# A change to a kernel

A Trainium2 kernel in Tile for eight cores. Each change is traced through the code before it is run; then its result is given, and at the end why.

## The inputs

From the reference program:

~~~python
D_MODEL = 1024
BATCH = 1
SEQ = 256
DEPTH = 1
GRID_W = 64
CTX_LEN = 256
N_MOD = 6
EPS = 1e-6
HGRN_HEADS = 8
HGRN_DK = 128
HGRN_DV = 128
HGRN_W = HGRN_HEADS * HGRN_DK
HGRN_CHUNK = 64
ATT_HEADS = 8
ATT_KV_HEADS = 2
ATT_GROUPS = ATT_HEADS // ATT_KV_HEADS
HEAD_DIM = 128
ATT_W = ATT_HEADS * HEAD_DIM
KV_W = ATT_KV_HEADS * HEAD_DIM
ROPE_AXIS_DIM = HEAD_DIM // 2
ROPE_THETA = 10000.0
Q_BLOCK = 128
N_BRANCH = 2
N_EXPERTS = 32
TOP_K = 4
D_EXPERT = 1024
SWIGLU_LIMIT = 7.0
SWIGLU_ALPHA = 1.702
IN_SIZES = (HGRN_W, HGRN_W, HGRN_W, HGRN_W, HGRN_W, ATT_W, KV_W, KV_W, D_MODEL, D_MODEL)
IN_COLS = sum(IN_SIZES)
kernel_name = "hybrid_hgrn2_gqa_moe_dit_layer"
_drawn_inputs = setup_float32
def setup_float32(seed: int = 0) -> dict:
    key = jax.random.key(0)
    ks = jax.random.split(key, 24)
    f32 = jnp.float32
    D = D_MODEL
    def nrm(k, shape, scale):
        return jax.random.normal(k, shape, f32) * scale
    return {
        "x": nrm(ks[0], (BATCH, SEQ, D), 1.0),
        "c": nrm(ks[1], (BATCH, D), 1.0),
        "ctx": nrm(ks[2], (BATCH, CTX_LEN, D), 1.0),
        "c_ctx": nrm(ks[3], (D,), 1.0),
        "w_mod": nrm(ks[4], (DEPTH, D, N_MOD * D), 0.5 * D ** -0.5),
        "b_mod": nrm(ks[5], (DEPTH, N_MOD * D), 0.02),
        "norm_g": 1.0 + nrm(ks[6], (DEPTH, 4, D), 0.05),
        "w_in": nrm(ks[7], (DEPTH, D, IN_COLS), D ** -0.5),
        "hgrn_lb": nrm(ks[8], (2, DEPTH + 1, HGRN_W), 0.1) + jnp.arange(DEPTH + 1, dtype=f32)[None, :, None],
        "hgrn_norm_g": 1.0 + nrm(ks[9], (DEPTH, HGRN_DV), 0.05),
        "qk_norm_g": 1.0 + nrm(ks[10], (DEPTH, 2, HEAD_DIM), 0.05),
        "w_branch": nrm(ks[11], (DEPTH, N_BRANCH, HGRN_W, D), HGRN_W ** -0.5),
        "w_out": nrm(ks[12], (DEPTH, D, D), D ** -0.5),
        "router_w": nrm(ks[13], (DEPTH, D, N_EXPERTS), D ** -0.5),
        "router_b": nrm(ks[14], (DEPTH, N_EXPERTS), 0.01),
        "w_up": nrm(ks[15], (DEPTH, N_EXPERTS, D, 2 * D_EXPERT), D ** -0.5),
        "b_up": nrm(ks[16], (DEPTH, N_EXPERTS, 2 * D_EXPERT), 0.02),
        "w_down": nrm(ks[17], (DEPTH, N_EXPERTS, D_EXPERT, D), D_EXPERT ** -0.5),
        "b_down": nrm(ks[18], (DEPTH, N_EXPERTS, D), 0.02),
    }
def setup_float32(seed=0):
    import zlib
    import numpy as np
    out = dict(_drawn_inputs(seed))
    spreads = {}
    factors = {'qk_norm_g': 4.889, 'router_b': 2.841, 'b_up': 8.0, 'b_down': 8.0}
    for name, (base, spread) in spreads.items():
        noise = np.random.default_rng([zlib.crc32(name.encode()), seed]).standard_normal(out[name].shape)
        drawn = base * np.exp(spread * noise) if base else spread * noise
        out[name] = __import__('jax').numpy.asarray(drawn.astype(out[name].dtype))
    for name, factor in factors.items():
        out[name] = (out[name] * factor).astype(out[name].dtype)
    return out
def setup_inputs():
    return {k: jnp.asarray(v).astype(jnp.bfloat16) for k, v in setup_float32(0).items()}
~~~

## The kernel

This version passes the check below. Parts that the changes do not touch are left out, as marked.

~~~python
from contextlib import ExitStack
import numpy as np
import ml_dtypes
from concourse import mybir, bass
A = mybir.ActivationFunctionType
O = mybir.AluOpType
AX = mybir.AxisListType
BF = mybir.dt.bfloat16
F32 = mybir.dt.float32
I32 = mybir.dt.int32
G8 = [list(range(8))]
ALL = ("core_a", "core_b", "hbm")
CAP = 88
N1, N2, N3 = 22, 6, 10
OVB = (256 - CAP) // 2
def input_shard_spec():
    return {
        "hgrn_lb": (None, None, ALL),
        "w_branch": (None, None, None, ALL),
        "w_out": (None, ALL, None),
        "w_up": (None, ALL, None, None),
        "b_up": (None, ALL, None),
        "w_down": (None, ALL, None, None),
    }
def _consts():
    p = np.arange(128)
    ident = np.eye(128)
    iota = np.tile(np.arange(128), (128, 1))
    triu = (p[:, None] < p[None, :]).astype(np.float64)
    R = np.zeros((128, 128))
# ... lines 31 to 49 left out
def kernel(tc, ins, outs):
    nc = tc.nc
    V, S, PE, PO, SY = nc.vector, nc.scalar, nc.tensor, nc.gpsimd, nc.sync
# ... lines 53 to 58 left out
        def __init__(self, eng):
            self.eng = eng
        def __getattr__(self, name):
            f = getattr(self.eng, name)
            return lambda *a, **k: tc.keep_in_program_order(f(*a, **k))
    VP, SP_, PEP = Pinned(V), Pinned(S), Pinned(PE)
    chain = []
    pace = [3]
    def bulk(out_ap, in_ap, depth=None):
        d = tc.keep_in_program_order(SY.dma_start(out=out_ap, in_=in_ap))
        depth = depth or pace[0]
        if len(chain) >= depth:
            tc.add_manual_dep(
                d.ins, chain[-depth].ins.name,
                mybir.DependencyInfo(mybir.DependencyClass.Sync, mybir.DependencyReason.DATA),
                reason="pace",
            )
        chain.append(d)
        return d
    def bc(ap, shape):
        return ap.to_broadcast(shape)
    with tc.sbuf_pool(name="per", bufs=1, side="left") as per, tc.sbuf_pool(name="ew01", bufs=1, side="left") as ew01, ExitStack() as esL:
        unit = [None] * 8
        for i in range(5):
            unit[i] = ew01.tile([128, 8192], BF, name=f"un{i}")
        UP = [(0, 1), (3, 4), (6, 7), (1, 2)]
        DN = [2, 5, 0, 3]
        def wup(e, k, mt):
            t = unit[UP[e][k // 4]]
            return t[:, (k % 4) * 2048 + mt * 128 : (k % 4) * 2048 + (mt + 1) * 128]
        def wdn(e, j, h):
            return unit[DN[e]][:, j * 1024 + h * 512 : j * 1024 + (h + 1) * 512]
# ... lines 91 to 111 left out
        def issue(n, after=None):
            for i in range(n):
                f, o_, i_ = next(chunk_it)
                d = f(o_, i_)
                if i == 0 and after is not None:
                    tc.add_manual_dep(
                        d.ins, after.ins.name,
                        mybir.DependencyInfo(mybir.DependencyClass.Sync, mybir.DependencyReason.DATA),
                        reason="hold",
                    )
        cb = per.tile([128, 512], BF, name="cb")
        ident, iota, triu, rotT = cb[:, 0:128], cb[:, 128:256], cb[:, 256:384], cb[:, 384:512]
        ones = per.tile([128, 128], BF, name="ones")
        V.memset(ones[:], 1.0)
        cst = per.tile([128, 2], F32, name="cst")
# ... lines 127 to 129 left out
        pT = per.tile([128, 87], F32, name="pT")
        bupT = per.tile([128, 64], F32, name="bupT")
        mg1 = per.tile([128, 8], F32, name="mg1")
        sc2 = per.tile([128, 8], F32, name="sc2")
        sh2 = per.tile([128, 8], F32, name="sh2")
        mg5 = per.tile([128, 8], F32, name="mg5")
        rw = per.tile([128, 8, 32], BF, name="rw")
        rb = per.tile([1, 32], BF, name="rb")
        bdn = per.tile([32, 1024], BF, name="bdn")
        xTr = per.tile([128, 8, 32], BF, name="xTr")
        x1 = per.tile([128, 8, 32], F32, name="x1")
        bdT = per.tile([128, 256], BF, name="bdT")
        tok = per.tile([128, 8, 256], BF, name="tok")
        x1row = per.tile([128, 256], F32, name="x1row")
        cwl = per.tile([128, 8], F32, name="cwl")
        def rstd_of(pool, o_ap, ssq_ap, n, shape, nm, tag=None):
            l = pool.tile(shape, F32, name=nm, tag=tag or nm)
            S.activation(l[:], ssq_ap, A.Ln, scale=1.0 / n, bias=eps[0 : shape[0], :])
            S.activation(o_ap, l[:], A.Exp, scale=-0.5)
        with tc.sbuf_pool(name="mix", bufs=1, side="right") as mp, ExitStack() as es2, ExitStack() as es1, tc.psum_pool(name="ps", bufs=1) as pp:
            p2 = es2.enter_context(tc.sbuf_pool(name="p2", bufs=1, side="right"))
            p1 = es1.enter_context(tc.sbuf_pool(name="p1", bufs=1, side="right"))
            NB = {"h": 3, "a": 2, "c": 3}
            def bank(shape, dt=F32, name="bk", tag="c"):
                return pp.tile(shape, dt, name=name, tag=tag, bufs=NB[tag])
            wsrc0 = p1.tile([128, 512], BF, name="wsrc")
            wsrc = wsrc0
            V.memset(wsrc0[:], 0.0)
            def warm(n, tag="c", bk=None):
                t = (bk or bank)([128, 512], name="warm", tag=tag)
                for i in range(n):
                    PEP.matmul(t[:], wsrc[:, 0:128], wsrc[:], start=True, stop=True)
            cc2 = mp.tile([128, 2, 8], BF, name="cc2")
# ... lines 163 to 165 left out
            xr = [p1.tile([128, 1024], BF, name=f"xr{b}") for b in range(4)]
            wma = p1.tile([128, 8, 256], BF, name="wma")
            PO.dma_start(out=cb[:], in_=bfc_d[:, :])
            for b in range(4):
                bulk(xr[b][:], (ctx if b < 2 else x)[(b % 2) * 128 : (b % 2) * 128 + 128, :])
                if b == 1:
                    pid = SY.partition_id()
                    kvh = pid // 4
                    bulk(wma[:], wm[:, :, bass.ds(pid * 256, 256)])
            prow = mp.tile([87, 128], BF, name="prow")
# ... lines 176 to 181 left out
            def load_w(nm, off, tile_=None, lo=0):
                t = tile_ if tile_ is not None else p2.tile([128, 8, 128], BF, name=nm)
                bulk(t[:, :, lo : lo + 128], wi3[:, :, bass.ds(off, 128)])
                return t
            wmb = p2.tile([128, 8, 512], BF, name="wmb")
            wff = load_w("wff", 2048 + pid * 128)
            wfb = load_w("wfb", 3072 + pid * 128)
            wv = p2.tile([128, 8, 256], BF, name="wv")
# ... lines 190 to 195 left out
            wgt = p2.tile([128, 8, 256], BF, name="wgt")
            load_w("wgt", 6656 + pid * 128, wgt, 0)
            load_w("wgt", 7680 + pid * 128, wgt, 128)
            fct = mp.tile([128, 128], F32, name="fct")
            S.dma_start(out=fct[:], in_=fc_d[:, :])
            msk = mp.tile([128, 128], I32, name="msk")
# ... lines 202 to 204 left out
            wbr = mp.tile([128, 2, 8, 128], BF, name="wbr")
            for h in range(2):
                bulk(wbr[:, h], ins["w_branch"][0, h].rearrange("(p k) n -> p k n", k=8))
            wout = mp.tile([128, 1024], BF, name="wout")
            bulk(wout[:], ins["w_out"][0], 6)
            pace[0] = 6
            xrow = mp.tile([32, 1024], BF, name="xrow")
# ... lines 212 to 214 left out
            brow = mp.tile([64, 128], BF, name="brow")
# ... lines 216 to 223 left out
            cs = mp.tile([128, 2, 8], F32, name="cs")
# ... lines 225 to 228 left out
            sT = mp.tile([128, 8, 2], BF, name="sT")
# ... lines 230 to 234 left out
            ma = mp.tile([128, 4], F32, name="ma")
            V.tensor_copy(ma[:], pm[:].rearrange("p j s -> p (j s)"))
            mA = mp.tile([128, 8, 4], F32, name="mA")
            with tc.collective(replica_groups=G8, shared_outs=[mA[:]], sems=1) as cc:
                (recv,) = cc.sems
                inc = cc.remote_dma_broadcast_einops(mA[:], ma[:], remote_sem=recv, repeat="R p f -> S p R f")
                cc.wait_inc(recv, inc, acquire=[mA[:]])
            warm(8)
            pps = bank([128, 87], BF, name="pps")
# ... lines 244 to 246 left out
            ssq = mp.tile([128, 4], F32, name="ssq")
            rs = mp.tile([128, 4], F32, name="rs")
            rl = mp.tile([128, 4], F32, name="rl")
            dhi = p1.tile([128, 4, 128], BF, name="dhi")
            dlo = p1.tile([128, 4, 128], BF, name="dlo")
            ssh = mp.tile([128, 2], F32, name="ssh")
            for b in range(4):
                jk = p1.tile([128, 1024], BF, name="jk", tag="jk", bufs=2)
# ... lines 255 to 270 left out
            sh0 = mp.tile([128, 8, 2], F32, name="sh0")
            sc0 = mp.tile([128, 8, 2], F32, name="sc0")
# ... lines 273 to 275 left out
            u = p2.tile([128, 8, 512], BF, name="u")
            uf = p1.tile([128, 8, 512], F32, name="uf")
            ul = p1.tile([128, 8, 512], BF, name="ul")
# ... lines 279 to 292 left out
            g2T = mp.tile([128, 2], F32, name="g2T")
            lbr = pT[:, 80:84].rearrange("p (d l) -> p d l", l=2)
            dlt = mp.tile([128, 2], F32, name="dlt")
# ... lines 296 to 306 left out
            vtok = mp.tile([128, 4, 256], BF, name="vtok")
            pvs = []
            def vproj(b2):
                pv = bank([128, 2, 256], name="pv")
                pvs.append(pv)
                for bb in range(2):
                    b = 2 * b2 + bb
                    for k in range(8):
                        PEP.matmul(pv[:, bb, :], u[:, k, b * 128 : (b + 1) * 128], wv[:, k, :], start=k == 0, stop=k == 7)
# ... lines 316 to 327 left out
            gk = p3.tile([128, 2, 512], F32, name="gk")
            kk_ = p3.tile([128, 2, 512], BF, name="kk")
            SB = 260
            cumL = p3.tile([128, 660], F32, name="cumL")
            cumC = p3.tile([128, 660], F32, name="cumC")
            onesf = p3.tile([128, 256], F32, name="onesf")
# ... lines 334 to 337 left out
            ge = [p3.tile([128, 512], F32, name=f"ge{d}") for d in range(2)]
            gl = [p3.tile([128, 512], F32, name=f"gl{d}") for d in range(2)]
            QE16 = p3.tile([128, 2, 256], BF, name="QE16")
            KE16 = p3.tile([128, 2, 256], BF, name="KE16")
            PO.memset(QE16[:], 0.0)
            PO.memset(KE16[:], 0.0)
            sel = p3.tile([128, 2, 2, 32], F32, name="sel")
            PO.memset(sel[:], 0.0)
            rotf = p3.tile([128, 128], F32, name="rotf")
            PO.tensor_copy(rotf[:], rotT)
            cosT = p3.tile([128, 4, 64], F32, name="cosT")
            sinT = p3.tile([128, 4, 64], F32, name="sinT")
# ... lines 350 to 367 left out
            qT = mp.tile([128, 256], BF, name="qT")
# ... lines 369 to 374 left out
            def expo(h, eng):
                W = 2 * h
                nb = 256 // W
                ref = cumL[:, h - 1 : h - 1 + 2 * (SB + 1)].rearrange("p (d x) -> p d x", d=2)[:, :, 0:256].rearrange("p d (n w) -> p d n w", w=W)[:, :, :, 0:1]
                D = p3.tile([128, 2, nb, W], F32, name=f"D{h}", tag="D", bufs=3)
                eng.tensor_tensor(D[:], latv.rearrange("p d (n w) -> p d n w", w=W), bc(ref, [128, 2, nb, W]), O.subtract)
                Dt[h] = D
            expo(64, PO)
            expo(32, PO)
            nr = p3.tile([128, 2], F32, name="nr")
            VP.tensor_scalar_mul(nr[:, 0:1], cumL[:, 127:128], -1.0)
            VP.tensor_scalar_mul(nr[:, 1:2], cumL[:, SB + 128 : SB + 129], -1.0)
            dC = p3.tile([128, 2, 256], BF, name="dC")
            SP_.activation(dC[:, 0, :], cumC[:, 0:256], A.Exp, scale=-1.0, bias=cumC[:, 255:256])
            SP_.activation(dC[:, 1, :], cumC[:, SB : SB + 256], A.Exp)
            kd = p3.tile([128, 2, 256], BF, name="kd")
            qk2 = p3.tile([128, 768], BF, name="qk2")
            qg = p3.tile([128, 768], F32, name="qg")
# ... lines 393 to 409 left out
            E128 = p3.tile([128, 2, 256], BF, name="E128", tag="E", bufs=3)
# ... lines 411 to 414 left out
            kdT = p3.tile([128, 4, 128], BF, name="kdT")
# ... lines 416 to 420 left out
            rqk = p3.tile([128, 768], F32, name="rqk")
# ... lines 422 to 426 left out
            rs_ = p3.tile([128, 2, 256], F32, name="rs_")
# ... lines 428 to 436 left out
            dL = p3.tile([128, 2, 256], BF, name="dL")
            qd = p3.tile([128, 2, 256], BF, name="qd")
            def levels(h):
                E_ = p3.tile([128, 2, 256 // (2 * h), 2 * h], BF, name=f"E{h}", tag="E", bufs=3)
                D = Dt[h]
                SP_.activation(E_[:, :, :, h:], D[:, :, :, h:], A.Exp)
                SP_.activation(E_[:, :, :, 0:h], D[:, :, :, 0:h], A.Exp, scale=-1.0)
                return E_
            def sig_a(e, in_ap):
                SP_.activation(e, in_ap, A.Exp, scale=-1.0)
            def sig_b(o_ap, e):
                SP_.activation(e, e, A.Ln, bias=one)
                SP_.activation(o_ap, e, A.Exp, scale=-1.0)
            att = bank([128, 2, 256], name="att", tag="h")
            QE, KE = {}, {}
            def prods(h, Ef):
                QE[h] = p3.tile([128, 2, 256], BF, name=f"QE{h}", tag="QE", bufs=2)
                KE[h] = p3.tile([128, 2, 256], BF, name=f"KE{h}", tag="KE", bufs=2)
                VP.tensor_tensor(QE[h][:], Ef, qb2, O.mult)
                VP.tensor_tensor(KE[h][:], Ef, kl, O.mult)
            def cross(h):
                W = 2 * h
                for n in range(256 // W):
                    base = n * W
                    b, p0 = base // 128, base % 128
                    PEP.matmul(att[p0 : p0 + h, b, base + h : base + W], KE[h][:, 0, base : base + h], QE[h][:, 0, base + h : base + W], start=True, stop=True)
                    PEP.matmul(att[p0 + h : p0 + W, b, base : base + h], KE[h][:, 1, base + h : base + W], QE[h][:, 1, base : base + h], start=True, stop=True, tile_position=(0, p0 + h))
# ... lines 464 to 483 left out
            paT = p3.tile([128, 4, 256], BF, name="paT")
            mx = [p3.tile([128, 1], F32, name=f"mx{tb}") for tb in range(2)]
            sm = [p3.tile([128, 1], F32, name=f"sm{tb}") for tb in range(2)]
            pr = [p3.tile([128, 512], BF, name=f"pr{tb}") for tb in range(2)]
            def softmax(tb):
                VP.reduce_max(mx[tb][:], pscs[tb][:], axis=AX.X)
                VP.tensor_scalar_mul(mx[tb][:], mx[tb][:], -(128.0**-0.5))
                SP_.activation(pr[tb][:], pscs[tb][:], A.Exp, scale=128.0**-0.5, bias=mx[tb][:], accum_out=sm[tb][:])
            def softmax2(tb):
                VP.reciprocal(sm[tb][:], sm[tb][:])
                VP.tensor_scalar_mul(pr[tb][:], pr[tb][:], sm[tb][:])
                ptp = bank([128, 4, 128], BF, name="ptp")
                for sb in range(4):
                    PEP.transpose(ptp[:, sb, :], pr[tb][:, sb * 128 : (sb + 1) * 128], ident)
                return ptp
            softmax(0)
            Ep = p3.tile([128, 2, 256], BF, name="Ep")
            En = p3.tile([128, 2, 256], BF, name="En")
# ... lines 502 to 524 left out
            gs = p3.tile([128, 256], F32, name="gs")
# ... lines 526 to 529 left out
            oaT = mp.tile([128, 256], BF, name="oaT")
# ... lines 531 to 538 left out
            QEd = p3.tile([128, 2, 256], BF, name="QEd")
            KEd = p3.tile([128, 2, 256], BF, name="KEd")
# ... lines 541 to 556 left out
            Sst = p3.tile([128, 2, 128], BF, name="Sst")
            SP_.activation(Sst[:], Sp[:], A.Copy)
            attT = p3.tile([128, 2, 256], BF, name="attT")
            SP_.activation(attT[:], att[:], A.Copy)
            mb = mp.tile([128, 4], F32, name="mb")
            SP_.activation(mb[:], pmb[:], A.Copy)
            VP.copy_predicated(sel[:].rearrange("p d b c -> p (d b c)"), msk[:], dia[:].rearrange("p d b c -> p (d b c)"))
            s2 = p3.tile([128, 2, 32], F32, name="s2")
# ... lines 565 to 577 left out
            osq = p3.tile([128, 256], BF, name="osq")
# ... lines 579 to 583 left out
            ro = p3.tile([128, 256], F32, name="ro")
# ... lines 585 to 587 left out
            ohT = mp.tile([128, 256], BF, name="ohT")
            oh_i = VP.tensor_tensor(ohT[:], gs[:], ro[:], O.mult)
            sgo = mp.tile([128, 2, 256], BF, name="sgo")
# ... lines 591 to 594 left out
            oag = p4.tile([128, 8, 256], BF, name="oag")
            ohg = p4.tile([128, 8, 256], BF, name="ohg")
            rcv = p4.tile([128, 8, 256], BF, name="rcv")
            mB = mp.tile([128, 8, 4], F32, name="mB")
            es4 = ExitStack()
            cc = es4.enter_context(tc.collective(replica_groups=G8, shared_outs=[oag[:], ohg[:], mB[:], rcv[:], tok[:], cwl[:]], sems=6))
            inc = cc.remote_dma_broadcast_einops(oag[:], oaT[:], remote_sem=cc.sems[0], repeat="R (q k) f -> S (R q) k f", sizes=dict(k=8))
            cc.wait_inc(cc.sems[0], inc, acquire=[oag[:]])
            inc = cc.remote_dma_broadcast_einops(ohg[:], ohT[:], remote_sem=cc.sems[1], repeat="R (q k) f -> S (R q) k f", sizes=dict(k=8))
            inc2 = cc.remote_dma_broadcast_einops(mB[:], mb[:], remote_sem=cc.sems[2], repeat="R p f -> S p R f")
            cc.wait_inc(cc.sems[1], inc, acquire=[ohg[:]])
            def branch(bi, g_, nm, tag):
                py_ = bank([128, 256], name=nm, tag=tag)
                for h in range(8):
                    PEP.matmul(py_[:], wbr[:, bi, h, :], g_[:, h, :], start=h == 0, stop=h == 7)
                return py_
# ... lines 611 to 613 left out
            ya = p4.tile([128, 256], BF, name="ya")
# ... lines 615 to 617 left out
            yb = p4.tile([128, 256], BF, name="yb")
            V.tensor_tensor(yb[:], pyh[:], sgo[:, 0, :], O.mult)
            V.tensor_tensor(yb[:], yb[:], ya[:], O.add)
            snd = p4.tile([128, 8, 8, 32], BF, name="snd")
# ... lines 622 to 633 left out
            warm(11)
            inc = cc.remote_dma_broadcast_einops(rcv[:], snd[:].rearrange("p s m j -> p s (m j)"), remote_sem=cc.sems[3], rearrange="R P S F -> S P R F")
            cc.wait_inc(cc.sems[2], inc2, acquire=[mB[:]])
            cc.wait_inc(cc.sems[3], inc, acquire=[rcv[:]])
            ew23 = esL.enter_context(tc.sbuf_pool(name="ew23", bufs=1, side="left", reuse_waits="tile"))
            for i in range(5, 8):
                unit[i] = ew23.tile([128, 8192], BF, name=f"un{i}")
# ... lines 641 to 647 left out
            mBf = p4.tile([128, 32], F32, name="mBf")
# ... lines 649 to 653 left out
            shc = p4.tile([128, 2, 8, 32], BF, name="shc")
# ... lines 655 to 660 left out
            def row_rstd(pool, src, nm, pspool=None):
                sq = pool.tile([128, 8, 32], BF, name=nm + "q")
                S.activation(sq[:], src, A.Square)
                pz_ = bank([128, 32], name="psr")
                for m in range(8):
                    PEP.matmul(pz_[:], ones[:], sq[:, m, :], start=m == 0, stop=m == 7)
                r_ = pool.tile([128, 32], F32, name=nm + "r")
                rstd_of(pool, r_[:], pz_[:], 1024.0, [128, 32], nm + "l")
                return bc(r_[:].unsqueeze(1), [128, 8, 32])
            def colb(t):
                return bc(t[:].unsqueeze(2), [128, 8, 32])
            warm(1)
            r1 = row_rstd(p4, pz, "z1")
            t1 = p4.tile([128, 8, 32], F32, name="t1")
# ... lines 675 to 677 left out
            def split_bf(src, nm):
                h_ = p4.tile([128, 8, 32], BF, name=nm + "h")
                VP.tensor_copy(h_[:], src)
                l_ = p4.tile([128, 8, 32], BF, name=nm + "l")
                VP.tensor_tensor(l_[:], src, h_[:], O.subtract)
                return h_, l_
            def to_rows(dst, parts):
                for g in range(4):
                    for kk in range(2):
                        for q, t_ in enumerate(parts):
                            PEP.matmul(dst[32 * g : 32 * g + 32, kk * 128 : (kk + 1) * 128], t_[:, 2 * g + kk, :], ident, start=q == 0, stop=q == len(parts) - 1, tile_position=(0, 32 * g))
            def router(dst, parts, last):
                for q, t_ in enumerate(parts):
                    for k in range(8):
                        PEP.matmul(dst, t_[:, k, :], rw[:, k, :], start=q == 0 and k == 0, stop=last and q == len(parts) - 1 and k == 7)
# ... lines 693 to 698 left out
            shrow = p4.tile([128, 256], F32, name="shrow")
            SP_.activation(shrow[:], psh[:], A.Copy)
            lgc = p4.tile([32, 32], F32, name="lgc")
            SP_.activation(lgc[:], plc[:], A.Copy)
            sq2 = p4.tile([128, 8, 32], BF, name="sq2")
            SP_.activation(sq2[:], x1[:], A.Square)
            xs = p4.tile([128, 8, 32], F32, name="xs")
# ... lines 706 to 720 left out
            r2 = p4.tile([128, 1], F32, name="r2")
            rstd_of(p4, r2[:], pr2[:], 1024.0, [128, 1], "r2l")
            lg = p4.tile([32, 32], F32, name="lg")
            VP.scalar_tensor_tensor(lg[:], plg[:], r2[0:32], lgc[:], O.mult, O.add)
            m8 = p4.tile([32, 8], F32, name="m8")
            VP.max(m8[:], lg[:])
            nm8 = p4.tile([32, 1], F32, name="nm8")
            VP.tensor_scalar_mul(nm8[:], m8[:, 0:1], -1.0)
            tro = p4.tile([128, 256], BF, name="tro")
            VP.scalar_tensor_tensor(tro[:], pxs[:], r2[:], shrow[:], O.mult, O.add)
            ex = p4.tile([32, 32], F32, name="ex")
            SP_.activation(ex[:], lg[:], A.Exp, bias=nm8[:])
            SP_.activation(x1row[:], px1[:], A.Copy)
            cwu = p4.tile([32, 32], F32, name="cwu")
            sme = p4.tile([32, 1], F32, name="sme")
            VP.scalar_tensor_tensor(cwu[:], lg[:], m8[:, 3:4], ex[:], O.is_ge, O.mult, accum_out=sme[:])
            VP.reciprocal(sme[:], sme[:])
            cws = p4.tile([32, 32], F32, name="cws")
            cw_i = VP.tensor_scalar_mul(cws[:], cwu[:], sme[:])
            inc1 = cc.remote_dma_broadcast_einops(cwl[:], cws[:], remote_sem=cc.sems[5], rearrange="R (b t) (S e) -> S (R t) (b e)", sizes=dict(b=2))
            inc0 = cc.remote_dma_broadcast_einops(tok[:], tro[:], remote_sem=cc.sems[4], repeat="R (i t) f -> S (R t) i f", sizes=dict(i=8))
            cc.wait_inc(cc.sems[5], inc1, acquire=[cwl[:]])
            cc.wait_inc(cc.sems[4], inc0, acquire=[tok[:]])
            es4.close()
            issue(64 - N1 - N2 - N3, cw_i)
            cwb = p4.tile([32, 32], BF, name="cwb")
# ... lines 747 to 749 left out
            cwT = p4.tile([32, 32], BF, name="cwT")
# ... lines 751 to 756 left out
            sgd = mp.tile([32, 1], F32, name="sgd")
            SP_.activation(sgd[:], sme[:], A.Sigmoid)
        with tc.sbuf_pool(name="moe", bufs=2, side="right", reuse_waits="tile") as mo, tc.psum_pool(name="ps2", bufs=1) as p2:
            def bank(shape, dt=F32, name="bk"):
                return p2.tile(shape, dt, name=name, tag="b", bufs=4)
            def warm2(n):
                t = bank([128, 512], name="warm")
                for i in range(n):
                    PEP.matmul(t[:], wsrc[:, 0:128], wsrc[:], start=True, stop=True)
            mko = mo.tile([128, 8], BF, name="mko", bufs=1)
            V.tensor_scalar(mko[:], cwl[:], 0.0, None, O.is_gt)
            cwlb = mo.tile([128, 8], BF, name="cwlb", bufs=1)
# ... lines 769 to 773 left out
            pos = mo.tile([128, 8], F32, name="pos", bufs=1)
# ... lines 775 to 779 left out
            fps = [p2.tile([128, 2, 256], F32, name=f"f{i}") for i in range(4)]
            oh = []
            for e in range(4):
                o1 = mo.tile([128, 2, CAP], BF, name=f"oh{e}", bufs=1)
# ... lines 784 to 786 left out
                if e == 1:
                    cnt = mo.tile([1, 8], I32, name="cnt", bufs=1)
                    V.tensor_copy(cnt[:, 0:4], pct[:])
                    V.reduce_max(cnt[:, 4:5], cnt[:, 0:4], axis=AX.X)
            warm2(2)
            pace[0] = 5
            def gather(e):
                g1 = mo.tile([128, 8, CAP], BF, name="xg", bufs=2)
                for h in range(2):
                    pgt = bank([128, 4, CAP], name="pgt")
                    for m in range(4):
                        for b in range(2):
                            PEP.matmul(pgt[:, m, :], tok[:, (2 * h + m // 2) * 2 + b, (m % 2) * 128 : (m % 2 + 1) * 128], oh[e][:, b, :], start=b == 0, stop=b == 1)
                    if h == 0:
                        S.activation(g1[:, 0:4, :], pgt[:], A.Copy)
                    else:
                        V.tensor_copy(g1[:, 4:8, :], pgt[:])
                return g1
            def up(e, g1, pt, mt0):
                for j in range(4):
                    for k in range(8):
                        PEP.matmul(pt[:, j, :], wup(e, k, mt0 + j), g1[:, k, :], start=k == 0, stop=k == 7)
            def slots(e):
                pws = bank([CAP, 1], name="pws")
                for b in range(2):
                    PEP.matmul(pws[:], oh[e][:, b, :], cwlb[:, b * 4 + e : b * 4 + e + 1], start=b == 0, stop=b == 1)
                w1 = mo.tile([CAP, 1], F32, name="w1")
                V.tensor_copy(w1[:], pws[:])
                pst = bank([CAP, 2, 128], BF, name="pst")
                for b in range(2):
                    PEP.transpose(pst[:, b, :], oh[e][:, b, :], ident)
                sc = mo.tile([CAP, 256], BF, name="sc")
                V.tensor_copy(sc[:].rearrange("p (s b q) -> p b s q", s=8, b=2), pst[:].rearrange("p b (s q) -> p b s q", s=8))
                return w1, sc
            def scatter(e, ysb, sc, ms):
                for m in ms:
                    PEP.matmul(fps[m // 2][:, m % 2, :], ysb[:, m * 128 : (m + 1) * 128], sc[:], start=e == 0 and m % 2 == 0, stop=e == 3, skip_group_check=True)
            def swiglu(e, act, hh, pgl, pln):
                gl = mo.tile([128, 4, CAP], BF, name="gl")
                ln = mo.tile([128, 4, CAP], BF, name="ln")
                sg = mo.tile([128, 4, CAP], BF, name="sg")
                for j in range(4):
                    mt = 4 * hh + j
                    V.tensor_scalar(gl[:, j, :], pgl[:, j, :], bupT[:, e * 16 + mt : e * 16 + mt + 1], 7.0, O.add, O.min)
                    S.activation(ln[:, j, :], pln[:, j, :], A.Identity, bias=bupT[:, e * 16 + 8 + mt : e * 16 + 8 + mt + 1])
                S.activation(sg[:], gl[:], A.Sigmoid, scale=1.702)
                V.tensor_scalar(ln[:], ln[:], -7.0, 7.0, O.max, O.min)
                V.tensor_tensor(sg[:], sg[:], gl[:], O.mult)
                V.scalar_tensor_tensor(act[:, 4 * hh : 4 * hh + 4, :], ln[:], 1.0, sg[:], O.add, O.mult)
            PARTS = ((0, 6), (6, 8))
            fs = [mo.tile([128, 8, m1 - m0, 32], BF, name=f"fs{h}", bufs=1) for h, (m0, m1) in enumerate(PARTS)]
            def evacuate(eng, h, m0, m1):
                b0 = m0 - PARTS[h][0]
                o_v = fs[h][:, :, b0 : b0 + m1 - m0, :].rearrange("p s m j -> p m s j")
                i_v = fps[m0 // 2][:, m0 % 2 : m0 % 2 + m1 - m0, :].rearrange("p m (s j) -> p m s j", s=8)
                if eng is VP:
                    VP.tensor_copy(o_v, i_v)
                else:
                    SP_.activation(o_v, i_v, A.Copy)
            def overflow():
                with tc.If(most > CAP):
                    with tc.For_i(0, 4, 1) as e:
                        n_e = nc.values_load(cnt[0:1, bass.ds(e, 1)], min_val=0, max_val=256)
                        with tc.If(n_e > CAP):
                            wu_d = ins["w_up"][0, bass.ds(e, 1)].rearrange("e (k p) n -> p (e k) n", p=128)
                            for k in range(8):
                                SY.dma_start(out=unit[6 + k // 4][:, (k % 4) * 2048 : (k % 4 + 1) * 2048], in_=wu_d[:, k, :])
                            wd_d = ins["w_down"][0, bass.ds(e, 1)].rearrange("e (k p) n -> p (e k) n", p=128)
                            SY.dma_start(out=unit[5][:].rearrange("p (k n) -> p k n", k=8), in_=wd_d)
                            pe = mo.tile([128, 2], F32, name="ov_pos", bufs=1)
                            ce = mo.tile([128, 2], BF, name="ov_cw", bufs=1)
                            be = mo.tile([128, 16], F32, name="ov_b", bufs=1)
                            for b in range(2):
                                V.tensor_scalar(pe[:, b : b + 1], pos[:, bass.ds(e + 4 * b, 1)], -float(CAP), None, O.add)
                                V.tensor_copy(ce[:, b : b + 1], cwlb[:, bass.ds(e + 4 * b, 1)])
                            V.tensor_copy(be[:], bupT[:, bass.ds(e * 16, 16)])
                            ohv = mo.tile([128, 2, 2, OVB], BF, name="ov_oh", bufs=1)
                            for b in range(2):
                                V.tensor_scalar(ohv[:, b, 0], iota[:, 0:OVB], pe[:, b : b + 1], None, O.is_equal)
                            V.tensor_scalar(pe[:], pe[:], -float(OVB), None, O.add)
                            for b in range(2):
                                V.tensor_scalar(ohv[:, b, 1], iota[:, 0:OVB], pe[:, b : b + 1], None, O.is_equal)
                            gv = mo.tile([128, 8, 2 * OVB], BF, name="ov_x", bufs=1)
                            for k in range(8):
                                pv = bank([128, 2 * OVB], name="ov_p")
                                for b in range(2):
                                    PE.matmul(pv[:], tok[:, (k // 2) * 2 + b, (k % 2) * 128 : (k % 2 + 1) * 128], ohv[:, b].rearrange("p q s -> p (q s)"), start=b == 0, stop=b == 1)
                                V.tensor_copy(gv[:, k, :], pv[:])
                            av = mo.tile([128, 8, 2 * OVB], BF, name="ov_a", bufs=1)
                            with tc.For_i(0, 8, 1) as mt:
                                pgv = bank([128, 2 * OVB], name="ov_g")
                                plv = bank([128, 2 * OVB], name="ov_l")
                                for pt, m0 in ((pgv, 0), (plv, 1024)):
                                    for k in range(8):
                                        PE.matmul(pt[:], unit[6 + k // 4][:, bass.ds((k % 4) * 2048 + m0 + mt * 128, 128)], gv[:, k, :], start=k == 0, stop=k == 7)
                                glv = mo.tile([128, 2 * OVB], BF, name="ov_gl", bufs=1)
                                lnv = mo.tile([128, 2 * OVB], BF, name="ov_ln", bufs=1)
                                sgv = mo.tile([128, 2 * OVB], BF, name="ov_sg", bufs=1)
                                V.tensor_scalar(glv[:], pgv[:], be[:, bass.ds(mt, 1)], 7.0, O.add, O.min)
                                V.tensor_scalar(lnv[:], plv[:], be[:, bass.ds(mt + 8, 1)], 7.0, O.add, O.min)
                                S.activation(sgv[:], glv[:], A.Sigmoid, scale=1.702)
                                V.tensor_scalar(lnv[:], lnv[:], -7.0, 1.0, O.max, O.add)
                                V.tensor_tensor(sgv[:], sgv[:], glv[:], O.mult)
                                V.tensor_tensor(av[:, bass.ds(mt, 1), :].rearrange("p o t -> p (o t)"), lnv[:], sgv[:], O.mult)
                            for q in range(2):
                                pw = bank([OVB, 1], name="ov_w")
                                for b in range(2):
                                    PE.matmul(pw[:], ohv[:, b, q], ce[:, b : b + 1], start=b == 0, stop=b == 1)
                                wv_ = mo.tile([OVB, 1], F32, name="ov_ws", bufs=1)
                                V.tensor_copy(wv_[:], pw[:])
                                pt = bank([OVB, 2, 128], BF, name="ov_t")
                                for b in range(2):
                                    PE.transpose(pt[:, b, :], ohv[:, b, q], ident)
                                scv = mo.tile([OVB, 256], BF, name="ov_sc", bufs=1)
                                V.tensor_copy(scv[:].rearrange("p (s b q) -> p b s q", s=8, b=2), pt[:].rearrange("p b (s q) -> p b s q", s=8))
                                yv = mo.tile([OVB, 1024], BF, name="ov_y", bufs=1)
                                for h in range(2):
                                    py = bank([OVB, 512], name="ov_py")
                                    for j in range(8):
                                        PE.matmul(py[:], av[:, j, q * OVB : (q + 1) * OVB], unit[5][:, j * 1024 + h * 512 : j * 1024 + (h + 1) * 512], start=j == 0, stop=j == 7)
                                    V.tensor_scalar_mul(yv[:, h * 512 : (h + 1) * 512], py[:], wv_[:])
                                for m in range(8):
                                    PE.matmul(fps[m // 2][:, m % 2, :], yv[:, m * 128 : (m + 1) * 128], scv[:], start=False, stop=True, skip_group_check=True)
            def up_half(e, hh, act, g1):
                pgl = bank([128, 4, CAP], name="pgl")
                up(e, g1, pgl, 4 * hh)
                pln = bank([128, 4, CAP], name="pln")
                up(e, g1, pln, 8 + 4 * hh)
                swiglu(e, act, hh, pgl, pln)
            def down(e, pys, act, js):
                for h in range(2):
                    for j in js:
                        PEP.matmul(pys[h][:], act[:, j, :], wdn(e, j, h), start=j == 0, stop=j == 7)
            def new_pd():
                return [bank([128, 4, CAP], name="pd") for h in range(2)]
            def down_cols(e, pd, act, js):
                for h in range(2):
                    for m in range(4):
                        for j in js:
                            PEP.matmul(pd[h][:, m, :], wdn(e, j, h)[:, m * 128 : (m + 1) * 128], act[:, j, :], start=j == 0 and m == 0, stop=j == 7, skip_group_check=True)
            def cols_out(pd, S=S, V=V):
                yT = mo.tile([128, 8, CAP], BF, name="yT")
                S.activation(yT[:, 0:4, :], pd[0][:], A.Copy)
                V.tensor_copy(yT[:, 4:8, :], pd[1][:])
                return yT
            def rows_of(yT, w1, S=S, V=V):
                pr_ = bank([CAP, 1024], BF, name="pyr")
                for m in range(8):
                    PEP.transpose(pr_[:, m * 128 : (m + 1) * 128], yT[:, m, :], ident)
                ysb = mo.tile([CAP, 1024], BF, name="ysb")
                S.activation(ysb[:, 0:512], pr_[:, 0:512], A.Copy, scale=w1[:])
                V.tensor_scalar_mul(ysb[:, 512:1024], pr_[:, 512:1024], w1[:])
                return ysb
            def new_act():
                return mo.tile([128, 8, CAP], BF, name="act")
            def new_py():
                return [bank([CAP, 512], name="py") for h in range(2)]
            def weighted(pys, w1, S=S, V=V):
                ysb = mo.tile([CAP, 1024], BF, name="ysb")
                S.activation(ysb[:, 0:512], pys[0][:], A.Copy, scale=w1[:])
                V.tensor_scalar_mul(ysb[:, 512:1024], pys[1][:], w1[:])
                return ysb
            g1, prev = gather(0), None
            for e in range(2):
                if e == 1:
                    issue(16)
                act = new_act()
                pgl = bank([128, 4, CAP], name="pgl")
                up(e, g1, pgl, 0)
                if e == 0:
                    most = nc.values_load(cnt[0:1, 4:5], min_val=0, max_val=256)
                if prev:
                    ysb = rows_of(*prev[:2])
                    sc_p = prev[2]
                w1, sc = slots(e)
                pln = bank([128, 4, CAP], name="pln")
                up(e, g1, pln, 8)
                swiglu(e, act, 0, pgl, pln)
                pgl = bank([128, 4, CAP], name="pgl")
                up(e, g1, pgl, 4)
                if prev:
                    scatter(e - 1, ysb, sc_p, range(8))
                pln = bank([128, 4, CAP], name="pln")
                up(e, g1, pln, 12)
                swiglu(e, act, 1, pgl, pln)
                pd = new_pd()
                down_cols(e, pd, act, range(4))
                g1 = gather(e + 1)
                down_cols(e, pd, act, range(4, 8))
                prev = (cols_out(pd), w1, sc)
            issue(17)
            act2 = new_act()
            pgl = bank([128, 4, CAP], name="pgl")
            up(2, g1, pgl, 0)
            ysb = rows_of(*prev[:2])
            pln = bank([128, 4, CAP], name="pln")
            up(2, g1, pln, 8)
            swiglu(2, act2, 0, pgl, pln)
            g3 = gather(3)
            pgl = bank([128, 4, CAP], name="pgl")
            up(2, g1, pgl, 4)
            scatter(1, ysb, prev[2], range(8))
            pln = bank([128, 4, CAP], name="pln")
            up(2, g1, pln, 12)
            swiglu(2, act2, 1, pgl, pln)
            act3 = new_act()
            up_half(3, 0, act3, g3)
            w2, sc2_ = slots(2)
            up_half(3, 1, act3, g3)
            w3, sc3 = slots(3)
            overflow()
            fr = [mo.tile([128, 8, 32 * (m1 - m0)], BF, name=f"fr{h}", bufs=1) for h, (m0, m1) in enumerate(PARTS)]
            es5 = ExitStack()
            cc = es5.enter_context(tc.collective(replica_groups=G8, shared_outs=[t[:] for t in fr], sems=2))
            y2 = mo.tile([CAP, 1024], BF, name="ysb")
            y3 = mo.tile([CAP, 1024], BF, name="ysb")
            LAST = {2: (act2, w2, sc2_, y2), 3: (act3, w3, sc3, y3)}
            pyq = {}
            def last_down(e, c0, c1, js=range(8)):
                if (e, c0) not in pyq:
                    pyq[e, c0] = bank([CAP, c1 - c0], name="pyq")
                for j in js:
                    PEP.matmul(pyq[e, c0][:], LAST[e][0][:, j, :], unit[DN[e]][:, j * 1024 + c0 : j * 1024 + c1], start=j == 0, stop=j == 7)
            def last_rows(eng, e, c0, c1):
                w_, y_ = LAST[e][1], LAST[e][3]
                if eng is VP:
                    VP.tensor_scalar_mul(y_[:, c0:c1], pyq[e, c0][:], w_[:])
                else:
                    SP_.activation(y_[:, c0:c1], pyq[e, c0][:], A.Copy, scale=w_[:])
            def send(h):
                return cc.remote_dma_broadcast_einops(fr[h][:], fs[h][:].rearrange("p s m j -> p s (m j)"), remote_sem=cc.sems[h], rearrange="R P S F -> S P R F")
            for q in range(3):
                c0, c1 = 256 * q, 256 * q + 256
                last_down(2, c0, c1)
                last_rows(SP_, 2, c0, c1)
                if q:
                    scatter(3, y3, sc3, (2 * q - 2, 2 * q - 1))
                    evacuate((SP_, VP)[q - 1], 0, 2 * q - 2, 2 * q)
                last_down(3, c0, c1)
                last_rows(VP, 3, c0, c1)
                scatter(2, y2, sc2_, (2 * q, 2 * q + 1))
            last_down(2, 768, 1024)
            last_rows(SP_, 2, 768, 1024)
            scatter(3, y3, sc3, (4, 5))
            evacuate(VP, 0, 4, 6)
            incs = [send(0)]
            last_down(3, 768, 896, range(4))
            last_down(3, 896, 1024, range(4))
            scatter(2, y2, sc2_, (6, 7))
            last_down(3, 768, 896, range(4, 6))
            last_down(3, 896, 1024, range(4, 6))
            last_down(3, 768, 896, range(6, 8))
            last_rows(VP, 3, 768, 896)
            last_down(3, 896, 1024, range(6, 8))
            last_rows(SP_, 3, 896, 1024)
            warm2(1)
            scatter(3, y3, sc3, (6, 7))
            evacuate(SP_, 1, 6, 8)
            incs.append(send(1))
            SP_.preload_act_table_set("natural_log_exp_and_others")
            pf_, sq3, P3 = [], [], []
            pP = p2.tile([128, 256], F32, name="pP", tag="f3")
            for h, (m0, m1) in enumerate(PARTS):
                pf_.append(p2.tile([128, m1 - m0, 32], F32, name=f"pfin{h}", tag=f"f{h}"))
                PEP.matmul(pf_[h][:].rearrange("p m t -> p (m t)"), ident, bdT[:, 32 * m0 : 32 * m1], start=True, stop=False)
            for h in range(2):
                cc.wait_inc(cc.sems[h], incs[h], acquire=[fr[h][:]])
            es5.close()
            warm2(4)
            pr3 = bank([128, 1], name="pr3")
            for h, (m0, m1) in enumerate(PARTS):
                n = m1 - m0
                pff = pf_[h][:].rearrange("p m t -> p (m t)")
                for r in range(8):
                    PEP.matmul(pff, ident, fr[h][:, r, :], start=False, stop=r == 7)
                sq3.append(mo.tile([128, n, 32], BF, name=f"sq3{h}", bufs=1))
                SP_.activation(sq3[h][:], pf_[h][:], A.Square)
                P3.append(mo.tile([128, n, 32], BF, name=f"P3{h}", bufs=1))
                VP.tensor_tensor(P3[h][:], pf_[h][:], bc(mg5[:, m0:m1].unsqueeze(2), [128, n, 32]), O.mult)
            warm2(1)
            for h, (m0, m1) in enumerate(PARTS):
                n = m1 - m0
                for k in range(n):
                    for g in range(4):
                        PEP.matmul(pr3[32 * g : 32 * g + 32], sq3[h][:, k], ones[:, 0:1], start=h == 0 and k == 0, stop=h == 1 and k == n - 1, tile_position=(0, 32 * g), skip_group_check=True)
            for h, (m0, m1) in enumerate(PARTS):
                for m in range(m0, m1):
                    g, kk = m // 2, m % 2
                    PEP.matmul(pP[32 * g : 32 * g + 32, kk * 128 : (kk + 1) * 128], P3[h][:, m - m0, :], ident, start=True, stop=True, tile_position=(0, 32 * g))
            r3 = mo.tile([128, 1], F32, name="r3", bufs=1)
            rstd_of(mo, r3[:], pr3[:], 1024.0, [128, 1], "r3l")
            oro = mo.tile([128, 256], BF, name="oro", bufs=1)
            VP.scalar_tensor_tensor(oro[:], pP[:], r3[:], x1row[:], O.mult, O.add)
            orr = [mo.tile([32, 8, 256], BF, name=f"orr{g}", bufs=1) for g in range(4)]
            with tc.collective(replica_groups=G8, shared_outs=[t[:] for t in orr], sems=4) as cc:
                for g in range(4):
                    inc = cc.remote_dma_broadcast_einops(orr[g][:], oro[32 * g : 32 * g + 32], remote_sem=cc.sems[g], repeat="R p f -> S p R f")
                for g in range(4):
                    cc.wait_inc(cc.sems[g], inc, acquire=[orr[g][:]])
            out_v = out.rearrange("(r t) (g f) -> g t r f", t=32, g=4)
            for g in range(4):
                (SY, S)[g % 2].dma_start(out=out_v[g], in_=orr[g][:])
~~~

## The check

Each version is built for the chip and then run in the instruction-level simulator with its race detector on. The run must end, and the outputs must be finite and agree with the reference within bounds. A version can fail by a data race, a semaphore race, a deadlock, NaN or inf, wrong values, a read of memory that it has not written, or a refusal by the build. The simulator fills memory that was never written with NaN and refuses most reads of bytes that still belong to an earlier tile. Tile gives a tile its slot at its first write; tiles of one tag take their slots in the order in which the code first writes them, while other ready work may be reordered; a deadlock over slots is found when the kernel is built. The race detector takes semaphore waits and drains, with what follows from them, as order. Queue order serves between TensorE's matmuls and transposes, except in the row-tile case below; on another engine it does not order a compute instruction's write after an earlier compute instruction's read, whatever the distance. It also counts as data races, when nothing orders them, two engines on one PSUM bank and 32-partition quadrant, reads included; two matmuls from different row tiles of one tiling mode into one bank and quadrant; and two Pool instructions in which different Q7 cores both read or both write the same 16 partitions, the cores being counted from each operand's start partition. A wait on an engine's compute instruction covers its earlier compute instructions. Most reads of SBUF or PSUM bytes last written under another tensor's name are refused, padding included.

## Change 1, to the kernel above

~~~diff
--- before.py
+++ after.py
@@ -1052,7 +1052,7 @@
             for h in range(2):
                 cc.wait_inc(cc.sems[h], incs[h], acquire=[fr[h][:]])
             es5.close()
-            warm2(4)
+            warm2(2)
             pr3 = bank([128, 1], name="pr3")
             for h, (m0, m1) in enumerate(PARTS):
                 n = m1 - m0
@@ -1077,12 +1077,12 @@
             rstd_of(mo, r3[:], pr3[:], 1024.0, [128, 1], "r3l")
             oro = mo.tile([128, 256], BF, name="oro", bufs=1)
             VP.scalar_tensor_tensor(oro[:], pP[:], r3[:], x1row[:], O.mult, O.add)
-            orr = [mo.tile([32, 8, 256], BF, name=f"orr{g}", bufs=1) for g in range(4)]
-            with tc.collective(replica_groups=G8, shared_outs=[t[:] for t in orr], sems=4) as cc:
-                for g in range(4):
-                    inc = cc.remote_dma_broadcast_einops(orr[g][:], oro[32 * g : 32 * g + 32], remote_sem=cc.sems[g], repeat="R p f -> S p R f")
-                for g in range(4):
+            orr = [mo.tile([16, 8, 256], BF, name=f"orr{g}", bufs=1) for g in range(8)]
+            with tc.collective(replica_groups=G8, shared_outs=[t[:] for t in orr], sems=8) as cc:
+                for g in range(8):
+                    inc = cc.remote_dma_broadcast_einops(orr[g][:], oro[16 * g : 16 * g + 16], remote_sem=cc.sems[g], repeat="R p f -> S p R f")
+                for g in range(8):
                     cc.wait_inc(cc.sems[g], inc, acquire=[orr[g][:]])
-            out_v = out.rearrange("(r t) (g f) -> g t r f", t=32, g=4)
-            for g in range(4):
-                (SY, S)[g % 2].dma_start(out=out_v[g], in_=orr[g][:])
+            out_v = out.rearrange("(r b t) (g f) -> g b t r f", b=2, t=16, g=4)
+            for g in range(8):
+                (SY, S)[g % 2].dma_start(out=out_v[g // 2, g % 2], in_=orr[g][:])
~~~

### Trace

1. Hunks in order.
   - `warm2(4)` becomes `warm2(2)`: fewer matmuls into one PSUM tile of tag "b".
   - `orr`: four `[32, 8, 256]` BF tiles become eight `[16, 8, 256]` tiles, names orr0 to orr7, `bufs=1`, pool `mo`.
   - The collective takes `sems=8` and lists eight `shared_outs`. Eight broadcasts read `oro[16 * g : 16 * g + 16]`, and eight waits follow.
   - `out_v` is rearranged with `b=2, t=16`, and eight stores alternate between SY and S.

2. The warm matmuls. `t = bank([128, 512], name="warm")` takes one of the four "b" slots, and each matmul has `start=True, stop=True`. With n=2 the tile is still written and nothing reads it. Only the number of matmuls into this tile changes, not the tiles of the tag, so the order of first writes is unchanged. No data depends on the count.

3. Which token does each new store carry? `pP[32 * g : 32 * g + 32, ...]` puts column group g on partitions 32g to 32g+31, with token t at 32g+t.
   - Send g=0 takes partitions 0-15: group 0, tokens 0-15. Its store is `out_v[0, 0]`.
   - Send g=3 takes 48-63: group 1, tokens 16-31. Its store is `out_v[1, 1]`.
   - Send g=7 takes 112-127: group 3, tokens 16-31. Its store is `out_v[3, 1]`.
   
   The row of `(r b t)` is 32r + 16b + t, and the column is 256g + f. For 256 rows r is 8. The view `[16, 8, 256]` equals the shape of `orr[g]`. The eight stores cover disjoint blocks of `out`, 16·8·256 elements each, 262144 in all. The index map is right.

4. Semaphores. Each send has its own `cc.sems[g]`, g = 0..7, and `sems=8` supplies exactly those. The wait loop reuses the last `inc` for every g. Is that value right for the others? All eight sends have the same shape, `[16, 256]` into `[16, 8, 256]`, and differ in the start partition of the source. The printed lines give no reason for differing counts, though the builder's own calculation is not printed. Each wait acquires its own `orr[g]`, and only afterwards is that tile stored. No semaphore is met by two sends.

5. Operands. `oro` is written whole by `VP.scalar_tensor_tensor(oro[:], pP[:], ...)` under its own name before any send. The source starts at partitions 16, 48, 80 and 112 belong to DMAs, not compute operands. The Trainium skill's partition rule concerns dim 0, and the slice steps partitions only there. Every byte of each `orr[g]` is filled: 16 partitions, eight values of R, 256 columns each.

6. Does the pool still have room? One `orr` tile needs 8·256·2 = 4096 bytes in every partition. Using 16 partitions does not halve that, since bytes are reserved on all 128. Four tiles took 16384 bytes; eight take 32768. The growth is 16 KiB per partition, so the total has to be formed.

7. Left side, live to the end of the kernel, each tile rounded up to 32 bytes.
   - Units: un0-un4 in `ew01` and un5-un7 in `ew23`, 8·8192·2 = 131072. `ew23` is entered on `esL`, so it stays open.
   - `per`: cb 1024, ones 256, cst 32, pT 352, bupT 256, four `[128, 8]` F32 tiles 128, rw 512, rb 64, bdn 2048, xTr 512, x1 1024, bdT 512, tok 4096, x1row 1024, cwl 32. Sum 11872.
   
   Left total 142944. Left-out lines can only add tiles to these.

8. Right side: "mix" is closed, and `mo` is open with `bufs=2` unless stated.
   - mko, cwlb, pos, cnt: 128. oh0-oh3: 4·352 = 1408.
   - xg 2·1408 = 2816; w1 64; sc 2·512 = 1024; gl, ln, sg 3·2·704 = 4224.
   - fs0 3072 + fs1 1024 = 4096; fr0 and fr1 the same, 4096.
   - Overflow, OVB = (256-88)/2 = 84: ov_pos 32, ov_cw 32, ov_b 64, ov_oh 672, ov_x 2688, ov_a 2688, ov_gl/ov_ln/ov_sg 3·352 = 1056, ov_ws 32, ov_sc 512, ov_y 2048. Sum 9824.
   - yT 2816, ysb 2·2048 = 4096, act 2816. Sum 9728.
   - sq3 512, P3 512, r3 32, r3l 64, oro 512. Sum 1632.
   
   Adding: 128 + 1408 + 2816 + 64 + 1024 + 4224 + 4096 + 4096 + 9824 + 9728 + 1632 = 39040 bytes without `orr`.

9. The limit. The Trainium skill's SBUF page gives trn2 224 KiB active per partition, less 16 KiB of DMA-descriptor scratch: 208 KiB, or 212992 bytes.
   - Before: 142944 + 39040 + 16384 = 198368. It fits with 14624 to spare, consistent with the kernel that passes.
   - After: 142944 + 39040 + 32768 = 214752, over by 1760 bytes.
   
   Could rounding account for it? The rounding in these sums is a few hundred bytes: 24 for cst, 4 for pT, 16 each for mko and cwlb, 24 for ov_pos, 28 each for several scalars, 48 for the three overflow tiles. Removing it leaves the sum over. Left-out lines (127-129, 769-779) may hold further tiles, which only enlarges the sum.

10. Could a new `orr` share bytes with a dead tile? The names orr0 to orr7 are eight tags, each with its own slot. Tags of the same pool such as ov_x or xg keep their slots while `mo` is open. `reuse_waits="tile"` is on the pool, and nothing printed merges tags. The units lie in other pools that are open until the end. The 16 KiB must therefore be new space between the two sides. The remaining doubt is whether the builder's exact ceiling is the approximate 208 KiB figure, since the margin is under 2 KiB.

11. Weighing. The index map, the semaphore count, the source slices and the store shapes all close as right, and the shorter warm-up affects no value. The one fault is space: the left side plus `mo` comes to 214752 bytes against 212992. It is independent of schedule and met while the kernel is built, before any race could be seen. The forecast is a refusal by the build for lack of SBUF, with a pass as the alternative if the ceiling is slightly higher.

Verdict before the run: the build refuses it (chance of passing: 25 in 100).

### Result

The version was refused by the build.

~~~text
ValueError: Not enough space for pool "moe" with 70.125 kb per partition, max_allocated=0 in MemoryType.SB. There was 68.25 kb per partition left
Pool allocated at kernel.py:852
~~~

## Trying a fix

Steps 6 to 9 found this fault. The 70.125 kb wanted by pool "moe" equal 39040 + 32768 = 71808 bytes; 68.25 kb, or 69888, were left, so 1920 are missing. Giving `orr0` the slot of the dead `fr0` saves 3072 and keeps eight sends.

~~~diff
--- before.py
+++ after.py
@@ -1078,5 +1078,5 @@
             oro = mo.tile([128, 256], BF, name="oro", bufs=1)
             VP.scalar_tensor_tensor(oro[:], pP[:], r3[:], x1row[:], O.mult, O.add)
-            orr = [mo.tile([16, 8, 256], BF, name=f"orr{g}", bufs=1) for g in range(8)]
+            orr = [mo.tile([16, 8, 256], BF, name=f"orr{g}", tag="fr0" if g == 0 else f"orr{g}", bufs=1) for g in range(8)]
             with tc.collective(replica_groups=G8, shared_outs=[t[:] for t in orr], sems=8) as cc:
                 for g in range(8):
~~~

Tag "fr0" grows from 3072 to 4096 bytes and tag "orr0" goes, so the pool needs 68736 of 69888 bytes. The new risk is reuse of a slot that peers write. `fr[0]` is last read by the matmuls into `pf_[0]`, which come before `oro`, and `shared_outs` must hold peers until that release. No cycle follows. A second fault in the eight-way collective remains possible. Chance of passing: 77 in 100.

The patched version passed the check.

The patched version passed, though it was not run on a chip. The pass confirms that 68736 bytes fit and that `orr0` can follow `fr0` in one slot with no race or deadlock reported. It does not show by what means `shared_outs` holds peers back. The patch cures the fault. It gives up the chance to receive into `orr0` before `fr[0]` is last read. No further place needs mending.

## Why change 1 failed

A tile's cost is its free-dimension bytes, rounded up, in every partition, because the allocator reserves a small tile's bytes on all 128. Fewer partitions per tile therefore save nothing, and each new name given without a `tag=` is a tag with its own slot. Both rules come from the language. Before the change four `orr` tiles put the pool at 55424 bytes, which fitted.

On a chip. The build refuses this version, so no program exists and nothing reaches a chip.

The trace in hindsight. The forecast was right, and steps 6 to 9 decided it. Step 8's sum for the pool is exact, so the left-out lines 769 to 779 add nothing to the pool's size.

Step 9 is false in two numbers: "over by 1760 bytes" is 1920, and "14624 to spare" is 14464. Its space left, 212992 - 142944 = 70048, exceeds the reported space by 160 bytes. The result settles the doubt of step 10 as far as it matters: the space left was slightly smaller than reckoned, not larger, though the message does not state the ceiling itself.

To carry over. When a change splits an SBUF tile into more tiles with fewer partitions, count the free-dimension bytes of each new tag in full, rounded up and times its `bufs`, and add up the pool against the space left; a tag shared with a dead tile of the same pool saves the smaller of the two.
